# A change to a kernel

A Trainium2 kernel in raw Bass. Each change is traced through the code before it is run; then its result is given, and at the end why.

## The inputs

From the reference program:

~~~python
D_MODEL = 1024
BATCH = 1
SEQ = 2048
DEPTH = 1
CTX_LEN = 256
GRID_W = 64
RMS_EPS = 1e-6
ROPE_BASE = 10000.0
GDN_HEADS = 4
GDN_DK = 128
GDN_DV = 128
GDN_QK_W = GDN_HEADS * GDN_DK
GDN_V_W = GDN_HEADS * GDN_DV
CONV_W = 5
CHUNK = 64
N_DIR = 2
FNET_GROUPS = 4
FNET_GROUP_CH = 64
FNET_W = FNET_GROUPS * FNET_GROUP_CH
NA_HEADS = 4
NA_DH = 64
NA_W = NA_HEADS * NA_DH
WIN_R = 8
WIN_C = 16
N_BRANCH = 3
N_EXPERTS = 16
EC_CAPACITY_FACTOR = 2
D_EXPERT = 1024
IN_SPLITS = (GDN_QK_W, GDN_QK_W, GDN_V_W, GDN_V_W, N_DIR * GDN_HEADS, N_DIR * GDN_HEADS,
             FNET_W, NA_W, NA_W, NA_W, N_BRANCH * D_MODEL)
N_IN = sum(IN_SPLITS)
kernel_name = 'hybrid_gdn_fnet_natten_ec_moe_dit'
_drawn_inputs = setup_inputs
def setup_inputs(seed: int = 0) -> dict:
    key = jax.random.key(seed)
    ks = jax.random.split(key, 26)
    f32 = jnp.float32
    L, D = DEPTH, D_MODEL
    nrm = lambda k, shape, s: jax.random.normal(k, shape, f32) * s
    dt = jnp.exp(jax.random.uniform(ks[11], (L, N_DIR, GDN_HEADS), f32, math.log(1e-3), math.log(1e-1)))
    return {
        'x': nrm(ks[0], (BATCH, SEQ, D), 1.0),
        'c': nrm(ks[1], (BATCH, D), 1.0),
        'ctx': nrm(ks[2], (BATCH, CTX_LEN, D), 1.0),
        'c_ctx': nrm(ks[3], (D,), 1.0),
        'w_mod': nrm(ks[4], (L, D, 6 * D), 0.5 * D ** -0.5),
        'b_mod': nrm(ks[5], (L, 6 * D), 0.01),
        'norm1_w': 1.0 + nrm(ks[6], (L, D), 0.1),
        'norm2_w': 1.0 + nrm(ks[7], (L, D), 0.1),
        'w_in': nrm(ks[8], (L, D, N_IN), D ** -0.5),
        'conv_w': nrm(ks[9], (L, CONV_W, 2 * GDN_QK_W + GDN_V_W), CONV_W ** -0.5),
        'a_log': jnp.log(jax.random.uniform(ks[10], (L, N_DIR, GDN_HEADS), f32, 1.0, 16.0)),
        'dt_bias': dt + jnp.log(-jnp.expm1(-dt)),
        'gdn_norm_w': 1.0 + nrm(ks[12], (L, GDN_DV), 0.1),
        'na_qn_w': 1.0 + nrm(ks[13], (L, NA_DH), 0.1),
        'na_kn_w': 1.0 + nrm(ks[14], (L, NA_DH), 0.1),
        'na_rpb': nrm(ks[15], (L, NA_HEADS, 2 * WIN_R - 1, 2 * WIN_C - 1), 0.1),
        'w_br_a': nrm(ks[16], (L, GDN_V_W, D), GDN_V_W ** -0.5),
        'w_br_b': nrm(ks[17], (L, FNET_W, D), FNET_W ** -0.5),
        'w_br_c': nrm(ks[18], (L, NA_W, D), NA_W ** -0.5),
        'w_out': nrm(ks[19], (L, D, D), D ** -0.5),
        'w_router': nrm(ks[20], (L, D, N_EXPERTS), D ** -0.5),
        'w_e_gate': nrm(ks[21], (L, N_EXPERTS, D, D_EXPERT), D ** -0.5),
        'w_e_up': nrm(ks[22], (L, N_EXPERTS, D, D_EXPERT), D ** -0.5),
        'w_e_down': nrm(ks[23], (L, N_EXPERTS, D_EXPERT, D), D_EXPERT ** -0.5),
    }
def setup_inputs(seed=0):
    import zlib
    import numpy as np
    out = dict(_drawn_inputs(seed))
    spreads = {}
    factors = {'ctx': 4.319,
     'b_mod': 6.684,
     'norm2_w': 3.073,
     'a_log': 4.632,
     'gdn_norm_w': 5.456,
     'na_qn_w': 8.0,
     'na_kn_w': 8.0,
     'na_rpb': 8.0}
    for name, (base, spread) in spreads.items():
        noise = np.random.default_rng([zlib.crc32(name.encode()), seed]).standard_normal(out[name].shape)
        drawn = base * np.exp(spread * noise) if base else spread * noise
        out[name] = __import__('jax').numpy.asarray(drawn.astype(out[name].dtype))
    for name, factor in factors.items():
        out[name] = (out[name] * factor).astype(out[name].dtype)
    return out
~~~

## The kernel

This version passes the check below. Parts that the changes do not touch are left out, as marked.

~~~python
from collections import namedtuple
from contextlib import ExitStack
import numpy as np
import concourse.bass as bass
from concourse import mybir
F32 = mybir.dt.float32
U32 = mybir.dt.uint32
I32 = mybir.dt.int32
F32R = mybir.dt.float32r
ACT = mybir.ActivationFunctionType
ALU = mybir.AluOpType
AX_X = mybir.AxisListType.X
P = 128
D = 1024
KD = D // P
CTX = 256
SEQ = 2048
T = CTX + SEQ
NT = T // P
CT = CTX // P
LT = SEQ // P
POS = NT + CT
EPS = 1e-6
H = 4
DK = 128
CONV = 5
PAD = CONV // 2
CONVW = T + 3 * PAD
CONVO = CONVW - 2 * PAD
GRID = 64
WR, WC = 8, 16
ROWS = SEQ // GRID
DH = 64
HP = 2
FN = 256
E = 16
CAP = 2 * SEQ // E
FE = 1024
NF = FE // P
NW = 3 * NF
RAW, CUT = NW // 2, NF
LEAD = CUT - 1
BLOCKS = [(0, CTX)] + [(CTX + 512 * b, 512) for b in range(4)]
NEG = -1e30
C_ID, C_ONE, C_BLK, C_ROT = 0, P, 2 * P, 3 * P
C_DIR = 4 * P
N_DIRT = 2
C_LEV = C_DIR + 2 * N_DIRT * P
N_LEV = 7
C_WIN = C_LEV + 2 * N_LEV * P
C_FLIP = C_WIN + GRID
C_W = C_FLIP + P
F_C4 = 0
F_N1 = F_C4 + FN
F_TW = F_N1 + 3 * P
F_K2 = F_TW + 2 * (SEQ // P)
F_W = F_K2 + 2 * P
K_SAME, K_PRE, K_BLK = 0, P, 2 * P
K_FOLD = 3 * P
K_SPR = K_FOLD + E // 2
# ... lines 61 to 67 stand in the diff
    def done(self, ins):
        self.n += 1
        return ins.then_inc(self.sem, 1)
    def settle(self):
        self.eng.wait_ge(self.sem, self.start + self.n)
def hold(eng, sem):
    eng.sem_inc(sem, 1)
def sbuf(nc, c, name, shape, dt=F32):
    return c.enter_context(nc.sbuf_tensor("sb_" + name, shape, dt))
def psum(nc, c, name, shape=(P, 512), dt=F32):
    return c.enter_context(nc.psum_tensor(name, list(shape), dt))
def sems(nc, c, prefix, names):
    made = {n: nc.alloc_semaphore(prefix + "_" + n) for n in names.split()}
    def clear():
        nc.clear_and_free_semaphores(list(made.values()))
        nc.all_engine_barrier()
    c.callback(clear)
    return namedtuple("Semaphores", list(made))(**made)
BANKS = 3
NB = len(BLOCKS)
TG = [(j, min(4, NT - j)) for j in range(0, NT, 4)]
NG = len(TG)
NROT = NB - 1
def before(b):
    if b >= BANKS:
        return b - BANKS, 0
    return max(x for x in range(NB) if x % BANKS == b), 1
def windows(eng, window):
    for kind in range(3):
        window((0, kind), (0, kind - 1) if kind > 0 else None, (0, kind - 2) if kind > 1 else None)
    with eng.Fori(1, H) as h:
        for kind in range(3):
            window((h, kind), (h - (kind == 0), (kind + 2) % 3), (h - (kind < 2), (kind + 1) % 3))
    window(None, (H - 1, 2), (H - 1, 1))
    window(None, None, (H - 1, 2))
def delta_inputs(nc, g, consts, eps):
    with ExitStack() as c:
        w = g.ring
        raw = sbuf(nc, c, "raw", [P, 3, CONVW])
        cv = sbuf(nc, c, "cv", [P, CONVO])
        sl = sbuf(nc, c, "sl", [P, 3, T])
        tt = sbuf(nc, c, "turned", [P, NT, P])
        rs = sbuf(nc, c, "rsb", [P, T])
        rope = sbuf(nc, c, "ropeb", [P, 2, SEQ])
        tmp = sbuf(nc, c, "tmp", [P, 512])
        cw = sbuf(nc, c, "cw", [P, H, 3, CONV])
        cc = sbuf(nc, c, "cc", [P, KD, 2])
        cs = sbuf(nc, c, "cs", [P, KD, 2])
        bcol = sbuf(nc, c, "bcol", [P, 2 * KD])
        n1 = sbuf(nc, c, "n1", [P, KD])
        wrow = sbuf(nc, c, "wrow", [P, 2, 512])
        acc = sbuf(nc, c, "acc", [P, 2, 512])
        flat_sl, flat_tt = sl[:].rearrange("p a t -> p (a t)"), tt[:].rearrange("p n c -> p (n c)")
        wcol = [flat_sl[:, i * 2 * D:(i + 1) * 2 * D] for i in range(3)] + [flat_tt[:, 0:2 * D], rs[:, 0:2 * D]]
        SLOTS = len(wcol)
        sqr = rope[:].rearrange("p a t -> p (a t)").rearrange("p (u k t) -> p u k t", u=2, k=4)
# ... lines 124 to 128 left out
        s = sems(nc, c, "di", "w0 w1 w2 tab zero conv proj rawp cdone silu sq sum root rec nrm perm mul rot tr trc stq stk stv stt "
# ... lines 130 to 138 left out
        nrs = acc
# ... lines 140 to 143 left out
        with nc.Block() as block:
            @block.sync
            def _(sp):
# ... lines 147 to 165 left out
                sp.dma_start(cw[:], g.conv_w).then_inc(s.tab, 16)
                sp.dma_start(consts[:, C_DIR:C_W], g.consts[:, C_DIR:C_W]).then_inc(s.rest, 16)
                sp.wait_ge(s.nsumh, 2 * NB)
                sp.dma_start(rope[:], g.rope).then_inc(s.tab, 16)
# ... lines 170 to 192 left out
            def _(pool):
# ... lines 194 to 202 left out
                def row_part(i):
                    k, j = i % KD, i // KD
                    dst = acc[:, j % 2]
# ... lines 206 to 243 left out
            def _(pe):
# ... lines 245 to 266 left out
                def sums(h, kind):
                    r = 2 * h + kind
                    pe.wait_ge(s.sq, r + 1)
                    for b, (t0, wd) in enumerate(BLOCKS):
                        wait(pe, s.root, NB * r + max(b - 1, 0))
                        nc.tensor.matmul(pn[:, b % 2, 0:wd], g.ones, cv[:, t0:t0 + wd], start=True, stop=True).then_inc(s.sum, 1)
                def transpose(h, kind):
# ... lines 274 to 278 left out
                    for j, (n0, cnt) in enumerate(TG):
                        wait(pe, s.trc, NG * m + max(j - 1, 0))
                        for i in range(cnt):
# ... lines 282 to 349 left out
            def _(act):
# ... lines 351 to 384 left out
                def activate(h, kind):
# ... lines 386 to 394 left out
                    if kind < 2:
                        own.settle()
                        nc.scalar.activation(cv[:, 0:T], sl[:, kind], ACT.Square).then_inc(s.sq, 1)
                def logs(h, kind):
                    r = 2 * h + kind
                    wait(act, s.nrm, r)
                    for b, (t0, wd) in enumerate(BLOCKS):
                        act.wait_ge(s.sum, NB * r + b + 1)
# ... lines 403 to 407 left out
                def copy_turned(h, kind):
                    m = 2 * h + kind - 1
                    wait(act, s.stt, 32 * m)
                    for j, (n0, cnt) in enumerate(TG):
                        act.wait_ge(s.tr, NG * m + j + 1)
                        nc.scalar.activation(tt[:, n0:n0 + cnt], pt[:, j % 2, 0:cnt * P], ACT.Copy).then_inc(s.trc, 1)
# ... lines 414 to 464 left out
            def _(dve):
# ... lines 466 to 473 left out
                own.done(nc.vector.tensor_tensor(g.mod1[:, 0], pcol[:, 0:KD], bcol[:, 0:KD, None].broadcast_to([P, KD, 2]), ALU.add))
                own.done(nc.vector.tensor_tensor(g.mod1[:, 1], pcol[:, KD:], bcol[:, KD:, None].broadcast_to([P, KD, 2]), ALU.add))
                own.settle()
                own.done(nc.vector.scalar_tensor_tensor(g.mod1[:, 1], g.mod1[:, 1], 1.0, n1[:, :, None].broadcast_to([P, KD, 2]),
                                                        ALU.add, ALU.mult))
                own.settle()
                for b, (t0, wd) in enumerate(BLOCKS):
                    which = 1 if b == 0 else 0
                    dve.wait_ge(s.nrs, b + 1)
                    for j in range(2):
                        part = g.hT[:, j * KH:(j + 1) * KH, t0:t0 + wd]
                        nc.vector.tensor_tensor(part, part, nrs[:, b % 2, None, 0:wd].broadcast_to([P, KH, wd]), ALU.mult).then_inc(s.nmul, 1)
# ... lines 486 to 489 left out
                dve.wait_ge(s.tab, 32)
                def convolve(h, kind, taps):
                    t = 3 * h + kind
                    if 0 in taps:
                        dve.wait_ge(s.rawp, NB * (t + 2))
                        wait(dve, s.silu, 2 * t)
                        if kind == 1:
                            dve.wait_ge(s.sum, NB * (2 * h + 1))
                        if kind == 2:
                            dve.wait_ge(s.sum, NB * (2 * h + 2))
# ... lines 500 to 511 left out
                def rotate(h, kind, b):
# ... lines 513 to 520 left out
                    own.settle()
# ... lines 522 to 539 left out
def mixer(nc, g):
# ... lines 541 to 591 left out
    with ExitStack() as c:
# ... lines 593 to 603 left out
        sm = sems(nc, c, "mi", "wt blk blkc ev evc z0 z1 tok vcp acp sq sum root rec nrm v")
        sd = sems(nc, c, "de", "par ea ay beta own sum ex gh tr row st")
# ... lines 606 to 613 left out
        x, y, t, acc, bet = (area[:, n * NT * 8:(n + 1) * NT * 8].rearrange("p (n h) -> p n h", h=8) for n in range(5))
# ... lines 615 to 621 left out
        v1 = zb[:].rearrange("p a t -> p (a t)")[:, 0:(LT - 1) * 2 * P].rearrange("p (n c) -> p n c", c=2 * P)
# ... lines 623 to 643 left out
        with nc.Block() as block:
            @block.sync
            def _(sp):
# ... lines 647 to 652 left out
                sp.dma_start(g.skew_d, rpad[:, None, :].broadcast_to([H * 15, GRID, 127])).then_inc(sa.sk, 16)
# ... lines 654 to 696 left out
            def _(pool):
# ... lines 698 to 709 left out
                def body(i, k):
# ... lines 711 to 714 left out
                    nc.gpsimd.tensor_tensor(qb[:, k % 2].rearrange("p (a t) -> p a t", a=2),
                                            g.qn[:, k % 2, bass.ds(at, GRID)][:, None, :].broadcast_to([P, 2, GRID]),
# ... lines 717 to 720 left out
            def _(pe):
# ... lines 722 to 736 left out
                def norm_sum(i):
# ... lines 738 to 740 left out
                    nc.tensor.matmul(pn[:, 0:wd], g.blk, sq[:, i % 2, 0:wd], start=True, stop=True).then_inc(sm.sum, 1)
                def decay_sums():
# ... lines 743 to 748 left out
                    last.then_inc(sd.sum, 1)
# ... lines 750 to 892 left out
            def _(act):
                a = nc.scalar.activation
                act.sem_inc(sm.ev, NL)
                def root(i):
                    wd = NORM[i][0].shape[-1]
                    act.wait_ge(sm.sum, i + 1)
                    wait(act, sm.nrm, i - 1)
                    a(rs[:, i % 2, 0:wd], pn[:, 0:wd], ACT.Sqrt, bias=g.eps[:, 0:1], scale=1.0 / DH).then_inc(sm.root, 1)
                def square(i, sem, done):
# ... lines 902 to 904 left out
                    wait(act, sm.sum, i - 1)
# ... lines 906 to 918 left out
                def exps(i, k):
# ... lines 920 to 923 left out
                    a(pb[:, u], sb[:, u], ACT.Exp, bias=mx[:, u, 1:2], accum_out=mx[:, u, 2:3]).then_inc(sa.ex, 1)
# ... lines 925 to 969 left out
                for n, (_, dst, ctx) in enumerate(REST, NZ):
                    for b in blocks(ctx):
# ... lines 972 to 985 left out
                        if (n, b) == (NZ, 3):
                            act.wait_ge(sd.sum, 1)
# ... lines 988 to 1019 left out
            def _(dve):
# ... lines 1021 to 1023 left out
                def decays():
# ... lines 1025 to 1027 left out
                    own.done(v.tensor_tensor(x, g.ab[:, :, 0:8], par[:, 1:2].broadcast_to([P, NT, 8]), ALU.add))
                    own.settle()
# ... lines 1030 to 1032 left out
                    own.settle()
                    own.done(v.tensor_scalar(t, y, 2.0, None, ALU.add))
                    own.settle()
                    own.done(v.reciprocal(t, t))
                    own.settle()
                    own.done(v.tensor_tensor(y, y, t, ALU.mult))
                    own.settle()
                    own.done(v.tensor_tensor(t, y, y, ALU.mult))
                    terms = 8
                    own.settle()
                    own.done(v.tensor_scalar(acc, t, 2.0 / (2 * terms + 1), 2.0 / (2 * terms - 1), ALU.mult, ALU.add))
                    for m in range(terms - 2, -1, -1):
                        own.settle()
                        own.done(v.tensor_tensor(acc, acc, t, ALU.mult))
                        own.settle()
                        own.done(v.tensor_scalar(acc, acc, 2.0 / (2 * m + 1), None, ALU.add))
                    own.settle()
                    own.done(v.tensor_tensor(acc, acc, y, ALU.mult))
                    own.settle()
                    own.done(v.tensor_tensor(x, x, acc, ALU.add))
                    own.settle()
                    dve.wait_ge(sd.ea, 1)
                    for d in range(2):
                        own.done(v.scalar_tensor_tensor(gdf[:, d, 0:NT], x[:, :, d * H:(d + 1) * H], -1.0,
                                                        par[:, 0:1, d * H:(d + 1) * H].broadcast_to([P, NT, H]), ALU.mult, ALU.mult))
                    own.settle()
# ... lines 1059 to 1062 left out
                    own.settle()
# ... lines 1064 to 1066 left out
                    own.settle()
                    dve.wait_ge(sd.ex, 4)
                    own.done(v.tensor_tensor(g.esb, g.esb, g.beta, ALU.mult))
                    own.settle()
# ... lines 1071 to 1077 left out
                def twiddle(q):
# ... lines 1079 to 1081 left out
                    tw = [f[:, 2 * q:2 * q + 2, None].broadcast_to([P, 2, FN]) for f in (twc, tws)]
# ... lines 1083 to 1119 left out
                for q in range(CH):
                    twiddle(q)
                    if q == CH // 2:
                        dve.wait_ge(sa.bt0, 64)
                        for hp in range(HP):
                            v.tensor_tensor(bt[:, hp], bt[:, hp], g.window[:, None, :].broadcast_to([P, 15, GRID]), ALU.add).then_inc(sa.pad, 1)
# ... lines 1126 to 1134 left out
def delta_rule(nc, g):
# ... lines 1136 to 1142 left out
    with ExitStack() as c:
# ... lines 1144 to 1152 left out
        after = sbuf(nc, c, "after", [P, 2, P], F32R)
        bank = [[psum(nc, c, f"dr{d}{b}", (P, H, P)) for b in "abcd"] for d in range(2)]
        names = ("ld0 ld1 gt mat exp sb dq kk mt qkp qkr qkv t0 me u0 vt pb pe pc vu t5 t5e um ke kg qg "
                 "ks r vp vn op su sup oe st0 st1 z aft held").split()
# ... lines 1157 to 1161 left out
        def heads(mask):
            return mask[:, None, :].broadcast_to([P, H, P])
# ... lines 1164 to 1184 left out
        with nc.Block() as block:
# ... lines 1186 to 1189 left out
            def col(t, d, at):
                return t[:, d, bass.ds(at, 1)].rearrange("p a h -> p (a h)")[:, :, None].broadcast_to([P, H, P])
# ... lines 1192 to 1223 left out
            def _(pool):
# ... lines 1225 to 1231 left out
                def renew(d, n, u):
                    q = s[d]
                    pool.wait_ge(q.vp, n + 1)
                    hold(pool, q.held)
# ... lines 1236 to 1259 left out
            def _(act):
# ... lines 1261 to 1276 left out
                def partial(d, n, lev):
                    q, (A, B, C_, D_) = s[d], bank[d]
                    act.wait_ge(q.pb, NL * n + lev)
                    wait(act, q.pc, NL * n + lev - 1)
                    a(pm[d][:, 0:H * HALF], flat(A)[:, 0:H * HALF], ACT.Copy).then_inc(q.pe, 1)
                def turned(d, n):
                    q, (A, B, C_, D_) = s[d], bank[d]
                    act.wait_ge(q.t5, n + 1)
                    act.wait_ge(q.pc, NL * n + NL - 1)
# ... lines 1286 to 1333 left out
            def _(pe):
# ... lines 1335 to 1353 left out
                def second(d, n, u, lev):
# ... lines 1355 to 1365 left out
                    last.then_inc(q.pc, 1)
# ... lines 1367 to 1490 left out
            def _(dve):
# ... lines 1492 to 1496 left out
                def mask(d, lev):
                    return g.level(1 - d, lev)[:, None, :].broadcast_to([P, H, P]).bitcast(U32)
                def update(d, n, u, lev):
                    q, (A, B, C_, D_) = s[d], bank[d]
                    dve.wait_ge(q.pc, NL * n + lev)
                    hold(dve, q.held)
# ... lines 1503 to 1516 left out
                def begin(d, n, u):
# ... lines 1518 to 1520 left out
                    hold(dve, q.held)
# ... lines 1522 to 1578 left out
def merge(nc, g):
# ... lines 1580 to 1585 left out
    with ExitStack() as c:
# ... lines 1587 to 1600 left out
        s = sems(nc, c, "me", "cst ldo ldh w0 w1 w2 w3 wh wl hh hl oh ol osum sq sum root inv rec oa gate sig br prod add y y0 y1 held")
# ... lines 1602 to 1619 left out
        def tiles(eng, b, more, tile):
# ... lines 1621 to 1625 left out
            for u in range(2):
                tile(b * KD + KD - 2 + u, u, False, u if more else None, not more and u == 1)
        with nc.Block() as block:
# ... lines 1629 to 1642 left out
            def _(pool):
# ... lines 1644 to 1655 left out
                def stores(b, tiles=KD // 2):
                    t0 = b * 512 if isinstance(b, int) else nc.gpsimd.snap(b * 512)
                    with nc.gpsimd.Fori(0, tiles) as jj:
                        for u in range(2):
                            j = nc.gpsimd.snap(jj * 2 + u)
                            pool.wait_ge(s.y, b * KD + jj * 2 + u + 1)
                            hold(pool, s.held)
# ... lines 1663 to 1674 left out
                with nc.gpsimd.Fori(0, NBK - 1) as b:
                    ahead = nc.gpsimd.snap(b + 1)
                    pool.wait_ge(s.oa, b + 1 + HEADS0)
                    hold(pool, s.held)
                    load_delta(ahead)
                    pool.wait_ge(s.ol, KD * (b + 1))
                    hold(pool, s.held)
# ... lines 1682 to 1693 left out
            def _(pe):
                def sums(b, heads):
# ... lines 1696 to 1698 left out
                    for h in heads:
# ... lines 1700 to 1702 left out
                        nc.tensor.matmul(pn[h % 2][:], g.ones, squares_first[h] if first else squares[:, h], start=True, stop=True).then_inc(s.sum, 1)
# ... lines 1704 to 1713 left out
                def block(b, more):
# ... lines 1715 to 1736 left out
                    tiles(nc.tensor, b, more, tile)
                blocks(nc.tensor, block)
            @block.scalar
            def _(act):
# ... lines 1741 to 1749 left out
                def root(b, heads):
                    for h in heads:
                        act.wait_ge(s.sum, H * b + h + 1)
# ... lines 1753 to 1773 left out
                def block(b, more):
# ... lines 1775 to 1794 left out
                    tiles(nc.scalar, b, more, tile)
# ... lines 1796 to 1808 left out
            def _(dve):
# ... lines 1810 to 1848 left out
                def block(b, more):
# ... lines 1850 to 1875 left out
                    tiles(nc.vector, b, more, tile)
# ... lines 1877 to 1884 left out
def project_out(nc, g):
    with ExitStack() as c:
# ... lines 1887 to 1900 left out
        pl = psum(nc, c, "plp")
        s = sems(nc, c, "po", "cst rt wh wl y0 y1 yh yl x0 x1 out half x1d ssq sr h2a h2 tr trc lg lgc st0 st1 held")
        s_ld, s_x, s_st = [s.y0, s.y1], [s.x0, s.x1], [s.st0, s.st1]
        def steps(eng, step):
            for u in range(2):
                step(u, u, True)
            with eng.Fori(1, LT // 2 - 1) as i:
                for u in range(2):
                    step(2 * i + u, u, True)
            for u in range(2):
                step(LT - 2 + u, u, u == 0)
        def first(t):
            return isinstance(t, int) and t == 0
        with nc.Block() as block:
            @block.sync
            def _(sp):
# ... lines 1917 to 1929 left out
                with nc.sync.Fori(1, LT // 2 - 1) as i:
# ... lines 1931 to 1934 left out
                for u in range(2):
                    load_x(LT - 2 + u, u)
            @block.gpsimd
            def _(pool):
                with nc.gpsimd.Fori(0, LT // 2) as i:
                    for u in range(2):
                        at = nc.gpsimd.snap(i * 2 * P + u * P)
                        pool.wait_ge(s.h2, 2 * i + u + 1)
                        hold(pool, s.held)
                        pool.dma_start(g.out[bass.ds(at, P)], xt[:, u]).then_inc(s_st[u], 16)
                        pool.dma_start(g.h2_d[bass.ds(at, P), 0:D], h2[:, u]).then_inc(s_st[u], 16)
                for u in range(2):
                    pool.wait_ge(s_st[u], 16 * LT)
            @block.tensor
            def _(pe):
# ... lines 1950 to 1969 left out
                def route(t):
# ... lines 1971 to 1974 left out
                    for k in range(KD):
                        last = nc.tensor.matmul(pl[:, 0:E], h2T[:, k], wr[:, k], start=(k == 0), stop=(k == KD - 1))
                    last.then_inc(s.lg, 1)
                def step(t, u, more):
# ... lines 1979 to 1984 left out
                steps(nc.tensor, step)
                route(LT - 2)
                turn(LT - 1, (LT - 1) % 2)
                route(LT - 1)
            @block.scalar
            def _(act):
# ... lines 1991 to 1995 left out
                def spread(t, u):
                    act.wait_ge(s.x1d, t + 1)
                    a(h2[:, u], xt[:, u], ACT.Square, accum_out=st[:, 0:1]).then_inc(s.ssq, 1)
# ... lines 1999 to 2001 left out
                def logits(t):
                    at = t if isinstance(t, int) else nc.scalar.snap(t)
                    act.wait_ge(s.lg, t + 1)
                    a(g.logits[:, bass.ds(at, 1)].rearrange("p a e -> p (a e)"), pl[:, 0:E], ACT.Copy).then_inc(s.lgc, 1)
# ... lines 2006 to 2010 left out
                def step(t, u, more):
                    if first(t):
                        for k in range(KD):
                            a(wh[k], wo[k], ACT.Copy).then_inc(s.wh, 1)
                        high(t + 1, 1 - u)
                        return
                    spread(t - 1, 1 - u)
                    if more:
                        high(t + 1, 1 - u)
                    if not isinstance(t, int) or t > 1:
                        logits(t - 2)
                    turned(t - 1)
                high(0, 0)
                steps(nc.scalar, step)
                spread(LT - 1, (LT - 1) % 2)
                logits(LT - 2)
                turned(LT - 1)
                logits(LT - 1)
            @block.vector
            def _(dve):
                v = nc.vector
                def low(t, u):
                    dve.wait_ge(s.yh, t + 1)
                    v.tensor_tensor(yl[:, u], y[:, u], yh[:, u], ALU.subtract).then_inc(s.yl, 1)
                def residual(t, u):
                    dve.wait_ge(s_x[u], 8 * (t - u) + 16)
                    wait(dve, s.tr, 2 * t - 2)
                    for half in range(2):
                        cols = slice(half * 512, (half + 1) * 512)
                        dve.wait_ge(s.out, 2 * t + half + 1)
                        v.tensor_tensor(h2[:, u, cols], po[u][half][:], rows[:, 0, cols], ALU.mult).then_inc(s.half, 1)
                    dve.wait_ge(s.half, 2 * t + 2)
                    v.tensor_tensor(xt[:, u], xt[:, u], h2[:, u], ALU.add).then_inc(s.x1d, 1)
                def norm(t, u):
                    dve.wait_ge(s.sr, t + 1)
                    v.reciprocal(st[:, 1:2], st[:, 1:2]).then_inc(s.h2a, 1)
                    dve.wait_ge(s.h2a, 2 * t + 1)
                    v.scalar_tensor_tensor(h2[:, u], xt[:, u], st[:, 1:2], rows[:, 2], ALU.mult, ALU.mult).then_inc(s.h2a, 1)
                    dve.wait_ge(s.h2a, 2 * t + 2)
                    v.tensor_tensor(h2[:, u], h2[:, u], rows[:, 1], ALU.add).then_inc(s.h2, 1)
                def step(t, u, more):
                    if not first(t):
                        residual(t - 1, 1 - u)
                    if first(t):
                        for k in range(KD):
                            dve.wait_ge(s.wh, k + 1)
                            v.tensor_tensor(wl[k], wo[k], wh[k], ALU.subtract).then_inc(s.wl, 1)
                        low(t + 1, 1 - u)
                        dve.wait_ge(s.cst, 16)
                    else:
                        norm(t - 1, 1 - u)
                        if more:
                            low(t + 1, 1 - u)
                low(0, 0)
                steps(nc.vector, step)
                residual(LT - 1, (LT - 1) % 2)
                norm(LT - 1, (LT - 1) % 2)
def choose(nc, g):
# ... lines 2069 to 2075 stand in the diff
        tab = sbuf(nc, c, "ctab", [P, K_W])
# ... lines 2077 to 2084 stand in the diff
        named = sbuf(nc, c, "c_named", [P, 2, HT, 2, P])
        kept = sbuf(nc, c, "c_kept", [P, 2, P])
        part = sbuf(nc, c, "c_part", [P, 2, SUB])
        wide = sbuf(nc, c, "c_wide", [P, 2, HE, SUB])
        QS = [(h, j) for h in range(2) for j in (0, HT // 2)]
        ps = psum(nc, c, "aff_ps")
        pc = psum(nc, c, "cnt_ps")
        pl = psum(nc, c, "lim_ps")
        pt = psum(nc, c, "slot_ps")
        po = [psum(nc, c, f"pick_ps{n}") for n in range(2)]
        pf = psum(nc, c, "end_ps")
        same_e, earlier, block, fold, spread, his, los, toks = (
            tab[:, at:at + n] for at, n in ((K_SAME, P), (K_PRE, P), (K_BLK, P), (K_FOLD, HE), (K_SPR, SUB), (K_HI, SUB), (K_LO, SUB), (K_TOK, LT)))
        s = sems(nc, c, "ch", "tab high own ex aff tr trc acc cnt cut tally lim sum off slot turned lohi hi lo st wt pick keep wide end mg")
        with nc.Block() as blk:
            @blk.sync
            def _(sp):
                sp.dma_start(tab[:], g.ctab).then_inc(s.tab, 16)
                sp.dma_start(g.gt2, g.rows_d[:, 3]).then_inc(g.ew.gt, 16)
                for n in range(RAW):
                    sp.dma_start(g.we[:, n], g.w_ex[0, n]).then_inc(g.ew[n], 16)
                sp.wait_ge(s.aff, 2)
                for h in range(2):
                    sp.dma_start(g.h2_d[:, D:D + E].rearrange("(j h p) e -> p h j e", h=2, p=P)[:, h],
                                 lg2[:, h].rearrange("p (j e) -> p j e", e=E)).then_inc(s.st, 16)
                sp.wait_ge(s.st, 32)
            @blk.gpsimd
            def _(pool):
                for n in range(LEAD):
                    pool.wait_ge(s.high, n + 1)
                    nc.gpsimd.tensor_tensor(g.wel[:, n], g.we[:, n], g.weh[:, n], ALU.subtract)
            @blk.scalar
            def _(act):
                act.wait_ge(s.own, 2)
                nc.scalar.activation(g.logits, g.logits, ACT.Exp).then_inc(s.ex, 1)
                act.wait_ge(s.tr, 1)
                nc.scalar.activation(aff[:], ps[:, 0:2 * P], ACT.Copy).then_inc(s.trc, 1)
                for n in range(LEAD):
                    act.wait_ge(g.ew[n], 16)
                    nc.scalar.activation(g.weh[:, n], g.we[:, n], ACT.Copy).then_inc(s.high, 1)
                for q, (h, j0) in enumerate(QS):
                    act.wait_ge(s.lo, q + 1)
                    for j in range(j0, j0 + HT // 2):
                        nc.scalar.activation(named[:, h, j].rearrange("p u x -> p (u x)"), at_lo[:, h, j * E:(j + 1) * E].rearrange("p e l -> p (e l)"),
                                             ACT.Copy, scale=toks[:, 2 * j + h:2 * j + h + 1]).then_inc(s.wt, 1)
            @blk.tensor
            def _(pe):
                pe.wait_ge(s.aff, 2)
                for h in range(2):
# ... lines 2134 to 2147 stand in the diff
                last.then_inc(s.turned, 1)
                for q, (h, j0) in enumerate(QS):
                    pe.wait_ge(s.hi, q + 1)
                    for j in range(j0, j0 + HT // 2):
                        pe.wait_ge(s.wt, HT * h + j + 1)
                        for u in range(2):
                            last = nc.tensor.matmul(po[u][:, 0:P], at_hi[:, h, j * E + u * HE:j * E + (u + 1) * HE].rearrange("p e i -> p (e i)"),
                                                    named[:, h, j, u], start=(h == 0 and j == 0), stop=(h == 1 and j == HT - 1))
                last.then_inc(s.pick, 1)
                pe.wait_ge(s.wide, 1)
                for x in range(2):
                    last = nc.tensor.matmul(pf[:, x * SUB:(x + 1) * SUB], wide[:, x].rearrange("p i l -> p (i l)"), spread, start=True, stop=True)
                last.then_inc(s.end, 1)
            @blk.vector
            def _(dve):
                v = nc.vector
                own = Steps(dve, s.own)
                lg = g.logits
                over = red[:, :, None].broadcast_to([P, LT, E])
                own.done(v.tensor_reduce(red[:], lg, AX_X, ALU.max))
                own.settle()
                own.done(v.tensor_tensor(lg, lg, over, ALU.subtract))
                dve.wait_ge(s.ex, 1)
                own.done(v.tensor_reduce(red[:], lg, AX_X, ALU.add))
                own.settle()
                own.done(v.reciprocal(red[:], red[:]))
                own.settle()
                for h in range(2):
# ... lines 2176 to 2197 stand in the diff
                own.done(v.tensor_scalar(lim[:, 0:1], pl[:, 0:1], -1.0, float(CAP), ALU.mult, ALU.add))
# ... lines 2199 to 2205 stand in the diff
                own.done(v.tensor_copy(lim[:, 1:2], pl[:, 1:2]))
                own.settle()
                v.scalar_tensor_tensor(run[:], run[:], lim[:, 1:2], more[:], ALU.add, ALU.mult).then_inc(s.slot, 1)
                dve.wait_ge(s.turned, 1)
                flat = slot[:].rearrange("p h x -> p (h x)")
                v.tensor_scalar(flat, pt[:, 0:2 * P], -1.0, None, ALU.add).then_inc(s.lohi, 1)
                dve.wait_ge(s.lohi, 1)
                v.tensor_scalar(hi[:].rearrange("p h x -> p (h x)"), flat, 0x1F0, None, ALU.bitwise_and).then_inc(s.lohi, 1)
                v.tensor_scalar(lo[:].rearrange("p h x -> p (h x)"), flat, SUB - 1, None, ALU.bitwise_and).then_inc(s.lohi, 1)
                dve.wait_ge(s.lohi, 3)
                for h, j0 in QS:
                    at = slice(j0 * E, (j0 + HT // 2) * E)
                    n = HT // 2 * E
                    v.tensor_tensor(at_lo[:, h, at], lo[:, h, at][:, :, None].broadcast_to([P, n, SUB]),
                                    los[:, None, :].broadcast_to([P, n, SUB]), ALU.is_equal).then_inc(s.lo, 1)
                    v.tensor_tensor(at_hi[:, h, at], hi[:, h, at][:, :, None].broadcast_to([P, n, SUB]),
                                    his[:, None, :].broadcast_to([P, n, SUB]), ALU.is_equal).then_inc(s.hi, 1)
                dve.wait_ge(s.pick, 1)
                for u in range(2):
                    v.tensor_tensor(kept[:, u], po[u][:, 0:P], block, ALU.mult).then_inc(s.keep, 1)
                dve.wait_ge(s.keep, 2)
                own = Steps(dve, s.mg)
                own.done(v.tensor_reduce(part[:], kept[:].rearrange("p u (e l) -> p u l e", l=SUB), AX_X, ALU.add))
                own.settle()
                v.tensor_tensor(wide[:], part[:][:, :, None, :].broadcast_to([P, 2, HE, SUB]),
                                fold[:, None, :, None].broadcast_to([P, 2, HE, SUB]), ALU.mult).then_inc(s.wide, 1)
                dve.wait_ge(s.end, 1)
                for u in range(2):
                    own.done(v.tensor_copy(g.top_idx[:, :, u * HE:(u + 1) * HE], pf[:, u * SUB:(u + 1) * SUB].rearrange("p (a e) -> p a e", a=NS)))
                own.settle()
def experts(nc, g):
    HALF = CAP // P
    TURN = 5
    with ExitStack() as c:
        w, wh, wl, gt2 = g.we, g.weh, g.wel, g.gt2
        ti = sbuf(nc, c, "ti", [P, 2, HALF], U32)
        ta = sbuf(nc, c, "ta", [P, 2, HALF])
        xe = sbuf(nc, c, "xe", [P, HALF, D + E])
        xe_parts = sbuf(nc, c, "xe_parts", [P, 2, KD, 2, CAP], F32R)
        xh, xl = (xe_parts[:, :, :, part] for part in range(2))
        hid = sbuf(nc, c, "hid", [P, 2, CAP])
        hh, hl = (sbuf(nc, c, n, [P, NF, CAP], F32R) for n in ("hid_high", "hid_low"))
        sg, su = (sbuf(nc, c, n, [P, 2, CAP]) for n in ("sge", "sue"))
        yb = sbuf(nc, c, "ybe", [P, HALF, D])
        pg = [psum(nc, c, f"eg{n}") for n in range(2)]
        pu = [psum(nc, c, f"eu{n}") for n in range(2)]
        py = [[psum(nc, c, f"ey{a}{n}") for n in range(2)] for a in range(HALF)]
        s = sems(nc, c, "ex", "pick weight ga0 ga1 tr xh xl used front wh wl gsum usum sig hid hh hl yb sc0 sc1 held")
        s_w = list(g.ew[0:RAW])
        s_ga, s_sc = [s.ga0, s.ga1], [s.sc0, s.sc1]
        with nc.Block() as block:
            @block.sync
            def _(sp):
                def load(e, n):
                    sp.wait_ge(s.wl, NW * e + n - RAW + 1)
# ... lines 2261 to 2268 left out
            def _(pool):
                def gather(e, u):
# ... lines 2271 to 2273 left out
                    hold(pool, s.held)
# ... lines 2275 to 2277 left out
                def scatter(e, u, others, last_one=False):
                    pool.wait_ge(s_sc[1 - u], others)
                    for a in range(HALF):
                        if last_one or a == 0:
                            pool.wait_ge(s.yb, 4 * e + (2 * a + 2 if last_one else 4))
                            hold(pool, s.held)
# ... lines 2284 to 2300 left out
            def _(pe):
# ... lines 2302 to 2310 left out
                def expert(e, u, last_one):
                    pe.wait_ge(s.xl, 4 * e + 4)
                    for f in range(NF):
                        for n, bank, free in ((2 * f, pg[f % 2], s.gsum), (2 * f + 1, pu[f % 2], s.usum)):
                            pe.wait_ge(s.wl, NW * e + n + 1)
                            pe.wait_ge(free, NF * e + f + 1)
                            for k in range(KD):
                                high, low = (x[:, n % CUT, k * P:(k + 1) * P] for x in (wh, wl))
                                both = xe_parts[:, u, k].rearrange("p a t -> p (a t)")
                                if k > 0:
                                    nc.tensor.matmul(bank[:, 0:CAP], low, xh[:, u, k], start=False, stop=False)
                                last = nc.tensor.matmul(bank[:], high, both, start=(k == 0), stop=(k == KD - 1))
                                if k == 0:
                                    nc.tensor.matmul(bank[:, 0:CAP], low, xh[:, u, k], start=False, stop=False)
# ... lines 2325 to 2457 left out
def shape_tables():
    i = np.arange(P)
    t = np.zeros((P, C_W), np.float32)
    t[:, C_ID:C_ID + P] = np.eye(P)
    t[:, C_FLIP:C_FLIP + P] = np.eye(P)[::-1]
    t[:, C_ONE:C_ONE + P] = 1.0
    t[:, C_BLK:C_BLK + P] = (i[:, None] // DH) == (i[None, :] // DH)
    nf = DK // 4
    for half in range(2):
        for f in range(nf):
            a, b = half * 2 * nf + f, half * 2 * nf + nf + f
            t[b, C_ROT + a] = -1.0
            t[a, C_ROT + b] = 1.0
    l, m = i[:, None], i[None, :]
    for d in range(2):
        before, after = (l <= m, l > m) if d == 0 else (l >= m, l < m)
        at = C_DIR + d * N_DIRT * P
        t[:, at:at + P] = before
        t[:, at + P:at + 2 * P] = after
        for lev in range(N_LEV):
            size = 1 << lev
            pair = (l // (2 * size)) == (m // (2 * size))
            up, low = (l // size) % 2 == 1, (m // size) % 2 == 0
            mask = pair & up & low if d == 0 else pair & ~up & ~low
            at = C_LEV + (d * N_LEV + lev) * P
            t[:, at:at + P] = mask
    start = np.clip(np.arange(GRID) - WC // 2, 0, GRID - WC)
    j, col = i[:, None] % GRID, np.arange(GRID)[None, :]
    t[:, C_WIN:C_WIN + GRID] = np.where((col >= start[j]) & (col < start[j] + WC), 0.0, NEG)
    f = np.zeros((P, F_W), np.float64)
    same = (l // 64) == (m // 64)
    ang = 2 * np.pi * ((l % 64) * (m % 64) % 64) / 64
    f[:, F_C4:F_C4 + P] = same * np.cos(ang) / np.sqrt(SEQ * 64)
    f[:, F_C4 + P:F_C4 + 2 * P] = same * np.sin(ang) / np.sqrt(SEQ * 64)
    ang = 2 * np.pi * (l * m % P) / P
    for n, table in enumerate((np.cos(ang), np.sin(ang), -np.sin(ang))):
        f[:, F_N1 + n * P:F_N1 + (n + 1) * P] = table
    n2 = SEQ // P
    ang = 2 * np.pi * (i[:, None] * np.arange(n2)[None, :]) / SEQ
    f[:, F_TW:F_TW + n2], f[:, F_TW + n2:F_TW + 2 * n2] = np.cos(ang), np.sin(ang)
    lo = P // n2
    ang = 2 * np.pi * ((l // lo) * (m // lo) % n2) / n2
    same = (l % lo) == (m % lo)
    f[:, F_K2:F_K2 + P], f[:, F_K2 + P:F_K2 + 2 * P] = same * np.cos(ang), -1.0 * same * np.sin(ang)
    tok = np.arange(SEQ)
    inv = 10000.0 ** (-np.arange(nf) / nf)
    where = np.stack([tok // GRID, tok % GRID])
    ang = where[:, None, :] * inv[None, :, None]
    ang = np.repeat(ang[:, None], 2, axis=1).reshape(P, SEQ)
    rope = np.stack([np.cos(ang), np.sin(ang)], axis=1).astype(np.float32)
    k = np.zeros((P, K_W), np.float32)
    row, col = i[:, None], i[None, :]
    k[:, K_SAME:K_SAME + P] = (row % E) == (col % E)
    k[:, K_PRE:K_PRE + P] = ((row % E) == (col % E)) & (row // E < col // E)
    k[:, K_BLK:K_BLK + P] = (row // 16) == (col // 16)
    k[:, K_FOLD:K_FOLD + E // 2] = (row % (E // 2)) == np.arange(E // 2)[None, :]
    pair = np.arange(16)[None, :]
# ... lines 2515 to 2520 stand in the diff
                for n in ("w_e_gate", "w_e_up"))
    down = i["w_e_down"][0].reshape(E, FE // P, P, D)
    first = np.concatenate([gate, up], axis=2).reshape(E, 2 * FE // P, P, D)
    return np.concatenate([first, down], axis=1)
def layouts(i):
    tokens = np.concatenate([i["ctx"][0], i["x"][0]], axis=0)
    def col(v):
        return v.reshape(-1, P).T
    def tiles(m):
        return m.reshape(KD, P, -1, P).transpose(2, 1, 0, 3)
    w_in = i["w_in"][0]
    cuts = np.cumsum([0, 512, 512, 512, 512, 8, 8, 256, 256, 256, 256, 3 * D])
    part = [w_in[:, a:b] for a, b in zip(cuts[:-1], cuts[1:])]
    q, k, v, z, a, b, u, qn, kn, vn, gr = part
    wm, bm = i["w_mod"][0], i["b_mod"][0]
    out = {
        "xT": tokens.T.reshape(KD, P, T).transpose(1, 0, 2),
        "x": i["x"][0],
        "cc": np.stack([col(i["c"][0]), col(i["c_ctx"])], axis=-1),
        "w_mod_col": wm[:, :2 * D].reshape(KD, P, 2 * D).transpose(1, 0, 2),
        "w_mod_row": wm[:, 2 * D:].reshape(KD, P, 2, 2 * D).transpose(2, 0, 1, 3).reshape(2 * KD, P, 2 * D),
        "b_mod_col": col(bm[:2 * D]),
        "b_mod_row": bm[2 * D:],
        "norm1": col(i["norm1_w"][0]),
        "norm2": i["norm2_w"][0],
        "w_ch": tiles(np.concatenate([q, k, v, z, qn, kn, u], axis=1)),
        "w_tok": np.concatenate([vn, a, b], axis=1).reshape(KD, P, -1).transpose(1, 0, 2),
        "conv_w": i["conv_w"][0].reshape(CONV, 3, H, P).transpose(3, 2, 1, 0),
        "na_norm": np.stack([np.tile(i["na_qn_w"][0], 2), np.tile(i["na_kn_w"][0], 2)], axis=-1),
        "gdn_norm": i["gdn_norm_w"][0].reshape(P, 1),
        "w_gates": tiles(gr).reshape(3, KD, P, KD, P).transpose(1, 2, 0, 3, 4),
        "w_br": tiles(np.concatenate([i["w_br_a"][0], i["w_br_b"][0], i["w_br_c"][0]], axis=0)),
        "w_out": i["w_out"][0].reshape(KD, P, D).transpose(1, 0, 2),
        "w_router": i["w_router"][0].reshape(KD, P, E).transpose(1, 0, 2),
        "w_ex": expert_chunks(i),
        "rpb": i["na_rpb"][0].reshape(H * 15, 31),
        "a_log": i["a_log"][0].reshape(-1),
        "dt_bias": i["dt_bias"][0].reshape(-1),
    }
    out.update(shape_tables())
    return {n: np.ascontiguousarray(a) for n, a in out.items()}
def shared(tensors):
    class Shared(namedtuple("Tensors", list(tensors))):
        pass
    return Shared(**tensors)
SCRATCH = {
    "rows_d": (P, 4, D),
    "rowp_d": (P, 4 * D),
    "h_d": (P, KD, T),
    "q_d": (POS, P, H, P), "k_d": (POS, P, H, P), "kt_d": (POS, P, H, P), "vt_d": (POS, P, H, P),
    "z_d": (H, P, SEQ),
    "h2_d": (SEQ, D + E),
    "skew_d": (H * 15, GRID, 127),
    "oc_d": (2 * P, SEQ),
    "z2_d": (2, P, SEQ // P, FN),
# ... lines 2576 to 2580 left out
def program(nc, g, stages=99):
    with ExitStack() as c:
# ... lines 2583 to 2589 left out
        g.level = lambda d, lev: consts[:, C_LEV + (d * N_LEV + lev) * P:C_LEV + (d * N_LEV + lev + 1) * P]
# ... lines 2591 to 2607 left out
        g.logits = g.ab[:, 0:LT]
        g.top_idx = sbuf(nc, c, "top_idx", [P, CAP // P, E], U32)[:]
# ... lines 2610 to 2630 left out
def kernel(**inputs):
# ... lines 2632 to 2634 left out
    arrays = {"in_" + n: a for n, a in layouts({n: np.asarray(a) for n, a in inputs.items()}).items()}
# ... lines 2636 to 2641 left out
    return r.results[0]["out"].reshape(1, SEQ, D)
~~~

## The check

Each version is built for the chip and then run in the instruction-level simulator with its race detector on. The run must end, and the outputs must be finite and agree with the reference within bounds. A version can fail by a data race, a semaphore race, a deadlock, NaN or inf, wrong values, a read of memory that it has not written, or a refusal by the build. The simulator fills memory that was never written with NaN and refuses most reads of bytes that still belong to an earlier tile.

## Change 1, to the kernel above

~~~diff
--- before.py
+++ after.py
@@ -61,7 +61,8 @@
 K_HI = K_SPR + 16
 K_LO = K_HI + 16
 K_TOK = K_LO + 16
-K_W = K_TOK + LT
+K_STEP = K_TOK + LT
+K_W = K_STEP + 45
 class Steps:
     def __init__(self, eng, sem, start=0):
         self.eng, self.sem, self.start, self.n = eng, sem, start, 0
@@ -2069,7 +2070,8 @@
     HT = LT // 2
     NS = CAP // P
     SUB = 16
-    TOP = 29
+    ROUNDS = 15
+    LV = 3
     HE = E // 2
     with ExitStack() as c:
         lg2 = sbuf(nc, c, "lg2", [P, 2, HT * E])
@@ -2077,8 +2079,12 @@
         red = sbuf(nc, c, "redc", [P, LT])
         aff = sbuf(nc, c, "aff", [P, 2 * P])
         more, same, run = (sbuf(nc, c, n, [P, 2 * P]) for n in ("c_more", "c_same", "c_run"))
-        cand, drop = (sbuf(nc, c, n, [P, 1], I32) for n in ("c_cand", "c_drop"))
-        tall = sbuf(nc, c, "c_tall", [P, 4])
+        base, gain = (sbuf(nc, c, n, [P, 1], I32) for n in ("c_base", "c_gain"))
+        cand = sbuf(nc, c, "c_cand", [P, LV], I32)
+        steps = sbuf(nc, c, "c_steps", [P, ROUNDS, LV], I32)
+        passed = sbuf(nc, c, "c_passed", [P, 1])
+        held = sbuf(nc, c, "c_held", [P, LV])
+        tall = sbuf(nc, c, "c_tall", [P, LV + 3])
         lim = sbuf(nc, c, "c_lim", [P, 2])
         slot, lo, hi = (sbuf(nc, c, n, [P, 2, P], I32) for n in ("c_slot", "c_lo", "c_hi"))
         at_hi, at_lo = (sbuf(nc, c, n, [P, 2, P, SUB]) for n in ("c_at_hi", "c_at_lo"))
@@ -2134,14 +2140,14 @@
                     last = nc.tensor.transpose(ps[:, h * P:(h + 1) * P], lg2[:, h], g.ident)
                 last.then_inc(s.tr, 1)
                 pe.wait_ge(s.tab, 16)
-                for i in range(TOP + 1):
-                    pe.wait_ge(s.acc, i + 1)
-                    nc.tensor.matmul(pc[:, 0:1], same_e, tall[:, 0:1], start=True, stop=True).then_inc(s.cnt, 1)
+                for i in range(ROUNDS):
+                    pe.wait_ge(s.acc, LV * (i + 1))
+                    nc.tensor.matmul(pc[:, 0:LV], same_e, tall[:, 0:LV], start=True, stop=True).then_inc(s.cnt, 1)
                 pe.wait_ge(s.tally, 2)
-                nc.tensor.matmul(pl[:, 0:1], same_e, tall[:, 1:2], start=True, stop=False)
-                nc.tensor.matmul(pl[:, 0:1], earlier, tall[:, 2:3], start=False, stop=True).then_inc(s.lim, 1)
+                nc.tensor.matmul(pl[:, 0:1], same_e, tall[:, LV + 0:LV + 1], start=True, stop=False)
+                nc.tensor.matmul(pl[:, 0:1], earlier, tall[:, LV + 1:LV + 2], start=False, stop=True).then_inc(s.lim, 1)
                 pe.wait_ge(s.sum, 1)
-                nc.tensor.matmul(pl[:, 1:2], earlier, tall[:, 3:4], start=True, stop=True).then_inc(s.off, 1)
+                nc.tensor.matmul(pl[:, 1:2], earlier, tall[:, LV + 2:LV + 3], start=True, stop=True).then_inc(s.off, 1)
                 pe.wait_ge(s.slot, 1)
                 for h in range(2):
                     last = nc.tensor.transpose(pt[:, h * P:(h + 1) * P], run[:, h * P:(h + 1) * P], g.ident)
@@ -2176,22 +2182,27 @@
                     v.tensor_tensor(lg2[:, h].rearrange("p (j e) -> p j e", e=E), lg.rearrange("p (j h) e -> p h j e", h=2)[:, h],
                                     over.rearrange("p (j h) e -> p h j e", h=2)[:, h], ALU.mult).then_inc(s.aff, 1)
                 own = Steps(dve, s.cut)
-                own.done(v.memset(cand[:], 1 << TOP))
+                own.done(v.memset(base[:], 0))
+                dve.wait_ge(s.tab, 16)
+                own.done(v.tensor_copy(steps[:].rearrange("p r n -> p (r n)"), tab[:, K_STEP:K_STEP + ROUNDS * LV]))
                 own.settle()
                 dve.wait_ge(s.trc, 1)
-                level = cand[:].bitcast(F32)
-                for i in range(TOP + 1):
-                    v.tensor_scalar(more[:], aff[:], level, 0.0, ALU.is_ge, ALU.add, accum_out=tall[:, 0:1]).then_inc(s.acc, 1)
+                levels = cand[:].bitcast(F32)
+                for i in range(ROUNDS):
+                    own.done(v.tensor_tensor(cand[:], steps[:, i], base[:].broadcast_to([P, LV]), ALU.bitwise_or))
+                    own.settle()
+                    for n in range(LV):
+                        v.tensor_scalar((more, same, run)[n][:], aff[:], levels[:, n:n + 1], 0.0, ALU.is_ge, ALU.add, accum_out=tall[:, n:n + 1]).then_inc(s.acc, 1)
                     dve.wait_ge(s.cnt, i + 1)
-                    own.done(v.tensor_scalar(drop[:], pc[:, 0:1], float(CAP), float(1 << (TOP - i)), ALU.is_lt, ALU.mult))
+                    own.done(v.tensor_scalar(held[:], pc[:, 0:LV], float(CAP), 0.0, ALU.is_ge, ALU.add, accum_out=passed[:]))
                     own.settle()
-                    if i < TOP:
-                        own.done(v.scalar_tensor_tensor(cand[:], cand[:], 1 << (TOP - 1 - i), drop[:], ALU.bitwise_or, ALU.bitwise_xor))
-                    else:
-                        own.done(v.tensor_tensor(cand[:], cand[:], drop[:], ALU.bitwise_xor))
+                    own.done(v.tensor_scalar(gain[:], passed[:], float(1 << (2 * (ROUNDS - 1 - i))), None, ALU.mult))
                     own.settle()
-                v.tensor_scalar(more[:], aff[:], level, 0.0, ALU.is_gt, ALU.add, accum_out=tall[:, 1:2]).then_inc(s.tally, 1)
-                v.tensor_scalar(same[:], aff[:], level, 0.0, ALU.is_equal, ALU.add, accum_out=tall[:, 2:3]).then_inc(s.tally, 1)
+                    own.done(v.tensor_tensor(base[:], base[:], gain[:], ALU.bitwise_or))
+                    own.settle()
+                level = base[:].bitcast(F32)
+                v.tensor_scalar(more[:], aff[:], level, 0.0, ALU.is_gt, ALU.add, accum_out=tall[:, LV + 0:LV + 1]).then_inc(s.tally, 1)
+                v.tensor_scalar(same[:], aff[:], level, 0.0, ALU.is_equal, ALU.add, accum_out=tall[:, LV + 1:LV + 2]).then_inc(s.tally, 1)
                 dve.wait_ge(s.tally, 2)
                 own.done(v.tensor_tensor_scan(run[:], same[:], same[:], 0.0, ALU.add, ALU.max))
                 dve.wait_ge(s.lim, 1)
@@ -2199,7 +2210,7 @@
                 own.settle()
                 own.done(v.scalar_tensor_tensor(same[:], run[:], lim[:, 0:1], same[:], ALU.is_le, ALU.mult))
                 own.settle()
-                v.scalar_tensor_tensor(more[:], same[:], 1.0, more[:], ALU.mult, ALU.add, accum_out=tall[:, 3:4]).then_inc(s.sum, 1)
+                v.scalar_tensor_tensor(more[:], same[:], 1.0, more[:], ALU.mult, ALU.add, accum_out=tall[:, LV + 2:LV + 3]).then_inc(s.sum, 1)
                 dve.wait_ge(s.sum, 1)
                 own.done(v.tensor_tensor_scan(run[:], more[:], more[:], 0.0, ALU.add, ALU.max))
                 dve.wait_ge(s.off, 1)
@@ -2515,6 +2526,7 @@
     k[:, K_SPR:K_SPR + 16] = ((row // 16) == pair % (E // 2)) & ((row // 8) % 2 == pair // (E // 2))
     k[:, K_HI:K_HI + 16], k[:, K_LO:K_LO + 16] = 16 * np.arange(16), np.arange(16)
     k[:, K_TOK:K_TOK + LT] = i[:, None] + P * np.arange(LT)[None, :]
+    k[:, K_STEP:K_STEP + 45] = (np.arange(1, 4)[None, :] * 4.0 ** np.arange(14, -1, -1)[:, None]).reshape(-1)
     return {"consts": t, "rope": rope, "ftab": f.astype(np.float32), "ctab": k}
 def expert_chunks(i):
     gate, up = (i[n][0].reshape(E, KD, P, FE // P, P).transpose(0, 3, 2, 1, 4).reshape(E, FE // P, 1, P, D)
~~~

### Trace

1. The hunks, in diff order.
 - Constants: `K_STEP = K_TOK + LT`, and `K_W` grows by 45 columns.
 - `choose` header: `TOP = 29` gives way to `ROUNDS = 15`, `LV = 3`.
 - Buffers: `drop` goes. `base`, `gain` [P,1] I32, `cand` [P,3] I32, `steps` [P,15,3] I32, `passed` [P,1], `held` [P,3] arrive. `tall` widens from 4 to 6 columns.
 - PE: 15 count matmuls of 3 columns into `pc`, each behind `s.acc` at 3(i+1). The tally and offset matmuls read `tall` columns 3, 4 and 5.
 - DVE: a base-4 search over 15 rounds replaces 30 one-bit rounds. It uses `s.cut`, `s.acc`, `s.cnt` and a new wait on `s.tab`.
 - The later `accum_out` moves to column 5.
 - Host: `shape_tables` fills `K_STEP`.

2. Constants and host table. Is the table laid out as the kernel reads it? `np.arange(1, 4)[None, :] * 4.0 ** np.arange(14, -1, -1)[:, None]` has shape (15, 3). Flattened, element 3r+n is (n+1)·4^(14-r). The kernel copies `tab[:, K_STEP:K_STEP + ROUNDS * LV]`, 45 columns, into `steps` as "p (r n)", so `steps[:, 0]` is 2^28, 2^29, 3·2^28 and `steps[:, 14]` is 1, 2, 3. Each value has at most two significant bits, so fp32 holds it exactly, and the greatest, 805306368, fits int32. `tab` is allocated with `K_W`, and the array `k` with `K_W` too, so `sp.dma_start(tab[:], g.ctab)` covers the new columns. The declaration of `g.ctab` stands in omitted lines.

3. Is `tab` loaded before `steps` is copied? `dve.wait_ge(s.tab, 16)` stands directly before the copy, and the one DMA on `s.tab` adds 16. The Trainium skill says only the full 16 means that all the data landed. That DMA is the first instruction of the sync queue and waits for nothing, so the wait cannot block. `base` is written by the memset. `own.settle()` waits for `s.cut` 2, covering both before round 0 reads them.

4. Round 0 by hand. `cand = steps[:, 0] | base` gives 0x10000000, 0x20000000, 0x30000000; cut becomes 3 and is waited. Three compares write `more`, `same`, `run`, and `tall` columns 0, 1, 2; acc reaches 3. PE waits for 3, multiplies `same_e` by `tall[:, 0:3]`, and cnt becomes 1. DVE waits for 1, reads `pc[:, 0:3]`, and writes `held` and the sum `passed`; cut 4, waited. `gain = passed·4^14`, cut 5, waited. `base |= gain`, cut 6, waited. Each round adds 4 to cut: after round 7 it is 34 and acc is 24; after round 14 it is 62, acc 45, cnt 15. PE waits for 45 in its last trip. The numbers meet on both sides.

5. Is the base-4 search right? Counts fall as the level rises, so `held` has the form 1..1 0..0, and `passed` is the greatest digit whose level still has at least CAP tokens. A digit 0..3 times 4^(14-i) fills two bits that `base` has clear, so the OR is an addition. Fifteen digits cover bits 29..0, the same range that 1<<29 down to 1 covered. A softmax value is at most 1.0, 0x3F800000, below 2^30. No candidate exceeds 0x3FFFFFFF, so none has the bit pattern of NaN or inf. The final `base` is the greatest level with at least CAP tokens, the threshold the tally needs.

6. Does fp32 arithmetic spoil the integers? `passed` times a power of two is at most 3·2^28 with two significant bits, exact. The merging of bits is done by `bitwise_or` on two int32 tensors; the Trainium skill says that this mode passes raw bits, exact on the 32-bit lane. `base` may therefore hold 30 significant bits without loss. `level` and `levels` are bitcasts to F32, not conversions.

7. Can the three back-to-back compares disturb each other? They share the inputs `aff` and `cand`, and write three separate buffers and three separate columns. None reads what another writes. The next round's writes of `more`, `same`, `run` and `tall` come after `dve.wait_ge(s.cnt, i + 1)`, which PE raised only after acc 3(i+1), so both the earlier writes and PE's reads are finished.

8. Is `cand` rewritten while a compare still reads it? The same acc-to-cnt chain closes it. `base` is read by the `cand` OR, which is settled before `base` is written; `passed` and `gain` each have a settle between writer and reader, which the Trainium skill requires on this engine.

9. `pc` bank: PE's round i+1 matmul needs acc 3(i+2), raised by compares issued after the `held` read settled. DVE reads it only after cnt. No overlap of PE and DVE in that bank remains. The matmul has `start=True, stop=True`, so nothing accumulates between rounds, and its 3 columns lie in one bank.

10. After the loop: `level = base[:].bitcast(F32)`, with `base` settled. The tally writes columns 3 and 4, tally 2; PE reads `LV + 0` and `LV + 1`, the same columns. The last sum writes column 5, and PE reads `LV + 2:LV + 3` after sum 1. `run` has been scratch in the rounds, and the scan rewrites it after tally 2 with all compares complete. No use of `drop` or `TOP` is left in the printed code.

11. Semaphore meaning: `s.acc` and `s.cut` are raised by DVE alone, `s.cnt` by PE alone. When PE waits for 3(i+1), exactly that many increments can exist, since DVE then waits for cnt. No wait can be met by a wrong increment.

12. Operands and space. The broadcast `base[:].broadcast_to([P, LV])` is int32 with a zero step; the output and both inputs are int32. `held` takes one PSUM input, and the skill allows at most one. The pointer scalar `levels[:, n:n + 1]` is a [P,1] fp32 operand. Growth is about 0.4 KiB per partition, and the printed buffers of `experts`, roughly 70 KiB, exceed those of `choose` at nearly 60 KiB beside the same shared weights, so the growth is minor.

13. Weighing: no fault has been met. The riskiest new access is the reuse of `more`, `same`, `run` and `cand` by unsettled compares, and `dve.wait_ge(s.cnt, i + 1)` behind `pe.wait_ge(s.acc, LV * (i + 1))` closes it. What remains open is a builder rule about an operand form. The forecast is that the version passes with the same threshold as before.

Verdict before the run: it passes the check (chance of passing: 90 in 100).

### Result

The version passed the check. It also gave the right result on a Trainium2 chip.

## Why change 1 passed

A near version failed with a data race:

~~~text
RaceCondition: Single-core race (core 0)
WRITE(sb_c_more) without proper synchronization with prior op WRITE(sb_c_more) which is DVE instruction #1898, but this WRITE is only synchronized with DVE instructions through #1897.
[cut]
~~~

From that version to this one:

~~~diff
--- before.py
+++ after.py
@@ -2193,5 +2193,5 @@
                     own.settle()
                     for n in range(LV):
-                        v.tensor_scalar(more[:], aff[:], levels[:, n:n + 1], 0.0, ALU.is_ge, ALU.add, accum_out=tall[:, n:n + 1]).then_inc(s.acc, 1)
+                        v.tensor_scalar((more, same, run)[n][:], aff[:], levels[:, n:n + 1], 0.0, ALU.is_ge, ALU.add, accum_out=tall[:, n:n + 1]).then_inc(s.acc, 1)
                     dve.wait_ge(s.cnt, i + 1)
                     own.done(v.tensor_scalar(held[:], pc[:, 0:LV], float(CAP), 0.0, ALU.is_ge, ALU.add, accum_out=passed[:]))
~~~

The place most likely to break is the inner loop of three compares, which run back to back with no `own.settle()` between them. The near version gave all three the same output, `more[:]`. The checker reported `WRITE(sb_c_more)` against a prior `WRITE(sb_c_more)`, DVE instruction #1898, while the new write was ordered only through #1897. The pair is likely two neighbouring compares of one round, the earlier ordered work being the settled `cand` update.

The line that differs, `(more, same, run)[n][:]`, gives each compare its own scratch output. The accumulator outputs `tall[:, n:n + 1]` were already three columns, so no two compares in a round write the same bytes.

Between rounds the buffers are reused, but `dve.wait_ge(s.cnt, i + 1)` stands in between. PE raises that count only after `pe.wait_ge(s.acc, LV * (i + 1))`, and each compare adds one to `s.acc`, so all three are complete. The same chain protects the later tally writes and the scan into `run`.

The rule comes from the message: a second Vector write to the same bytes, though both are on the same engine, still needs completion of the first. The older loop had one compare per round, followed by its count wait.

The trace in hindsight. The forecast was right. Step 7 decided it: the compares "write three separate buffers and three separate columns", and the count wait covers reuse in the next round. Step 13 named the cross-round reuse, whose closing line is correctly given.

The search arithmetic holds on recount: `s.cut` is 2 before the rounds, 34 after round 7 and 62 at the end, with `s.acc` 45 and `s.cnt` 15.

One side figure is false. Step 12 says "nearly 60 KiB" for `choose`; the printed buffers add up to 61,836 bytes, about 60.4 KiB, still below the 71,840 bytes of `experts`.

Step 2 left the declaration of `g.ctab` open, as omitted, and step 13 left a builder rule open; the passing run settles both. The separate chip result was right too.

To carry over. When one Vector operation per round becomes several with no wait between them, check that every output differs, the discarded main output as well as the accumulator column, and that a completion wait precedes reuse in the next round.
